# A change to a kernel

A Trainium2 kernel in raw Bass. Each change is traced through the code before it is run; then its result is given, and at the end why.

## The inputs

From the reference program:

~~~python
D_MODEL = 1024
BATCH = 1
SEQ = 256
DEPTH = 1
BRANCH_W = D_MODEL // 2
POOL_WINDOWS = (2, 4, 8, 16)
N_POOL_GROUPS = len(POOL_WINDOWS)
POOL_GROUP_W = BRANCH_W // N_POOL_GROUPS
DILATED_GROUPS = ((128, 1), (512, 4), (2048, 16))
N_ATT_GROUPS = len(DILATED_GROUPS)
HEAD_DIM = 64
HEADS_PER_GROUP = BRANCH_W // HEAD_DIM
N_ATT_HEADS = N_ATT_GROUPS * HEADS_PER_GROUP
QKV_W = N_ATT_HEADS * HEAD_DIM
Q_BLOCK = 128
NUM_BUCKETS = 32
MAX_DISTANCE = 1024
IN_W = 2 * BRANCH_W + 3 * QKV_W + BRANCH_W + 2 * D_MODEL
RMS_EPS = 1e-6
NEG_INF = -1e30
DEPTH_2 = 2
N_MIXERS = 2
N_CONV_LAYERS = (DEPTH_2 + N_MIXERS - 1) // N_MIXERS
N_ATTN_LAYERS = DEPTH_2 // N_MIXERS
CONV_WIDTH = 3
N_HEADS = 16
N_KV_HEADS = 4
HEAD_DIM_2 = D_MODEL // N_HEADS
GROUP = N_HEADS // N_KV_HEADS
WINDOW = 128
BLOCK = 128
NEG_INF_2 = -1e30
N_BUCKETS = 32
MAX_DISTANCE_2 = 128
PEER_HEADS = 8
N_KEYS = 128
N_EXPERTS = N_KEYS * N_KEYS
PEER_TOPK = 16
QUERY_DIM = 256
SUB_DIM = QUERY_DIM // 2
def setup_inputs(seed=0):
    out = dict(first_inputs(seed))
    for name, value in second_inputs(seed + 1).items():
        if name != "x":
            out[name + "_2"] = value
    return out
def setup_inputs(seed=0):
    import zlib
    import numpy as np
    out = dict(_drawn_inputs(seed))
    spreads = {}
    factors = {'b_gate': 8.0,
     'attn_norm_g_2': 8.0,
     'attn_sink_2': 8.0,
     'rel_bias_2': 8.0,
     'ffn_norm_g_2': 8.0,
     'peer_w_q_2': 3.716,
     'peer_subkeys_2': 3.732,
     'peer_u_2': 4.127,
     'peer_v_2': 3.7,
     'final_norm_g_2': 2.873}
    for name, (base, spread) in spreads.items():
        noise = np.random.default_rng([zlib.crc32(name.encode()), seed]).standard_normal(out[name].shape)
        drawn = base * np.exp(spread * noise) if base else spread * noise
        out[name] = __import__('jax').numpy.asarray(drawn.astype(out[name].dtype))
    for name, factor in factors.items():
        out[name] = (out[name] * factor).astype(out[name].dtype)
    return out
~~~

## The kernel

This version passes the check below. Parts that the changes do not touch are left out, as marked.

~~~python
from contextlib import ExitStack
import numpy as np
import concourse.bass as bass
from concourse import mybir
F32 = mybir.dt.float32
U32 = mybir.dt.uint32
ALU = mybir.AluOpType
ACT = mybir.ActivationFunctionType
AX_X = mybir.AxisListType.X
P = 128
SEQ = 256
D = 1024
TILES = SEQ // P
KC = D // P
# ... lines 15 to 17 left out
LOWEST = -3e38
UP = 2.0 ** 26
GUESS = float(0x5f3759df + 2 ** 30)
NEWTON = (3.0, 12.0, 768.0)
# ... lines 22 to 26 left out
HD = 64
# ... lines 28 to 37 left out
PEER_HEADS = 8
# ... lines 39 to 41 left out
UNITS = PEER_HEADS * TILES
GROUP = 2
RING = 8
RING_GROUPS = RING // GROUP
# ... lines 46 to 52 stand in the diff
QUERY_FILLS = (((0, 10), (1, 11), (2, 10)), ((0, 12), (2, 12), (1, 14)))
FREED_BY = {(0, 10): ("queries", 6), (1, 11): ("queries", 7), (2, 10): ("queries", 8),
            (0, 11): ("q2", 3), (2, 11): ("q2", 4), (1, 12): ("kv2", 4)}
KV_FILL, Q_FILLS, OUT_FILL = (1, 12), ((0, 11), (2, 11)), (1, 13)
MIXER_FILLS = (((0, 7), (1, 7)), ((1, 10), (2, 9)))
PARTS = ((0, 0), (0, 0), (1, 0), (2, 0), (3, 0), (0, 1), (1, 1), (2, 1), (3, 1))
NPARTS = len(PARTS)
PART_SLOTS = {2: (1, 2, 4, 5), 3: (15, 18, 19, 20), 4: (27, 29, 31, 33), 5: (42, 44, 46, 48), 6: (52, 54, 56, 58),
              7: (62, 64, 66, 68), 8: (71, 73, 75, 77)}
OUT_SLOTS = (7, 8, 9, 11, 12, 13, 16, 17)
QUERY_AT = {n: (part, m) for part, at_groups in PART_SLOTS.items() for m, n in enumerate(at_groups)}
QUERIES_OUT_AT = {at_groups[-1] + 1: part for part, at_groups in PART_SLOTS.items()}
KEYS_AT = {at_groups[-1] + 2: part for part, at_groups in PART_SLOTS.items()}
SCORES_OUT_AT = {at_groups[-1] + 3: part for part, at_groups in PART_SLOTS.items()}
RESIDUAL_AT, ROOT_AT, SCALED_AT, TURN_AT, TURNED_ACT_AT, TURNED_DVE_AT, CLEAR_AT = 29, 31, 33, 36, 37, 37, 40
TURN2_AT, TURNED2_AT, KV2_AT, KV2_OUT_AT, Q2_AT, Q2_OUT_AT = 83, 85, (86, 87, 89, 90), 92, ((94, 96, 98, 100), (103,)), 101
NORMS = [(0, 0), (0, 1), (1, 0), (2, 0), (1, 1), (2, 1), (3, 0), (3, 1), (4, 0), (4, 1), (5, 0), (5, 1), (6, 0), (6, 1)]
def landed_value(b, use):
    return 16 * sum(FILLS[b][:use + 1])
def done_value(b, use):
    return sum(1 for u in range(use + 1) if (b, u) not in FREED_BY)
def pair_value(layer, n, i=0):
    return layer * (UNITS * UNIT_GROUPS + SINGLES) + n + max(0, n - (UNITS * UNIT_GROUPS - SINGLES)) + i + 1
def step(norm, tile):
    return NORMS.index((norm, tile)) + 1
# ... lines 78 to 91 left out
def constants():
    c = np.zeros((P, C_ALL), np.float32)
    c[:, C_ID:C_ID + P] = np.eye(P)
    pos = np.arange(SEQ)
    for g in range(POOL_GROUPS):
        half = 1 << g
        count = np.minimum(pos + half - 1, SEQ - 1) - np.maximum(pos - half, 0) + 1
# ... lines 99 to 101 left out
def build(nc, A, out):
    with ExitStack() as ctx:
        def sb(name, shape, dt=F32):
            return ctx.enter_context(nc.sbuf_tensor(name, shape, dt))
        def sem(name):
            return ctx.enter_context(nc.semaphore(name))
        bias_rows1 = nc.dram_tensor("bias_rows1", [HEADS1, ROWS1], F32)
        bias_rows2 = nc.dram_tensor("bias_rows2", [HEADS2, REL], F32)
        ps = [ctx.enter_context(nc.psum_tensor(f"ps{i}", [P, 1024], F32)) for i in range(4)]
        psA, psB, psC, psD = ps
        wbuf = sb("wbuf", [P, 3, KC, 512])
        x = sb("x", [P, TILES, D])
        xn = sb("xn", [P, TILES, D])
        hT = sb("hT", [P, KC, SEQ])
        gain_row = sb("gain_row", [P, D])
        pf = sb("pf", [P, PF_ALL])
# ... lines 118 to 123 left out
        rinv = sb("rinv", [P, TILES])
# ... lines 125 to 129 left out
        def at(first, *shape):
            n = int(np.prod(shape))
            v = arena[:, first:first + n]
            if len(shape) == 2:
                v = v.rearrange("p (a b) -> p a b", a=shape[0])
            elif len(shape) == 3:
                v = v.rearrange("p (a b c) -> p a b c", a=shape[0], b=shape[1])
            return v
# ... lines 138 to 173 left out
        cT = at(7688, KC, SEQ)
# ... lines 175 to 178 left out
        scores = at(24320, TILES, 2 * PEER_HEADS, NKEYS)
# ... lines 180 to 200 left out
        w1 = at(24320, KC, 256)
        qT = at(18464, KC, SEQ)
        kT2 = at(20512, 2, SEQ)
        v2 = at(21024, TILES, 256)
        probT2 = at(21536, 2, 4 * P)
        prob2 = at(26368, 3, 2, BIAS2)
        zeros = at(28544, P)
        x_loaded = [sem(f"x_loaded{t}") for t in range(TILES)]
        const_loaded = sem("const_loaded")
        ident_loaded = sem("ident_loaded")
        param_loaded = sem("param_loaded")
        sinks_loaded = sem("sinks_loaded")
        rb_cleared = sem("rb_cleared")
        rb_loaded = sem("rb_loaded")
        pads_zero = sem("pads_zero")
        zeros_ready = sem("zeros_ready")
        rows_done = sem("rows_done")
        rows_copied = sem("rows_copied")
        rows_stored = sem("rows_stored")
        hank0_loaded = sem("hank0_loaded")
        hank4_loaded = sem("hank4_loaded")
        hT4_done = sem("hT4_done")
# ... lines 223 to 240 left out
        xn_done = sem("xn_done")
        tile_turned = sem("tile_turned")
# ... lines 243 to 287 left out
        scores_ready = sem("scores_ready")
# ... lines 289 to 313 left out
        def part_views(layer, part):
# ... lines 315 to 317 left out
            if part < 2 and layer:
                products, keyed = psA[:, 0:512], psA[:, 512:1024]
            else:
                products, keyed = psC[:, buf * 512:(buf + 1) * 512], psD[:, buf * 512:(buf + 1) * 512]
# ... lines 322 to 327 left out
        def _(sp):
# ... lines 329 to 331 left out
            sp.dma_start(pf[:], A["pf"]).then_inc(param_loaded, 16)
            def load_heads(i, b, first):
                sp.wait_ge(chunk_done[b], ONE + i)
                for g in range(NG):
                    at_col = i * P + first + g * 512
                    to = first_landed[g] if i == 0 and b == 0 else w_landed[b]
                    sp.dma_start(wbuf[:, b, :, g * P:(g + 1) * P], w_in[:, :, at_col:at_col + P]).then_inc(to, 16)
# ... lines 339 to 347 left out
            def load(b, use, src):
                if (b, use - 1) in FREED_BY:
                    reader, count = FREED_BY[b, use - 1]
                    sp.wait_ge({"queries": queries_done, "q2": q2_done, "kv2": kv2_done}[reader], count)
                else:
                    sp.wait_ge(chunk_done[b], ONE + done_value(b, use - 1))
                sp.dma_start(wbuf[:, b], src).then_inc(w_landed[b], 16)
# ... lines 355 to 371 left out
            sp.wait_ge(xn_done, step(1, 1))
            sp.dma_start(subk, A["subk"][0].rearrange("p (c n) -> p c n", c=16)).then_inc(subk_loaded, 16)
            sp.dma_start(gain_row[:], A["ffn_norm_g_2"][0].partition_broadcast(P)).then_inc(gain_loaded, 16)
# ... lines 375 to 388 left out
            sp.wait_ge(xn_done, step(3, 1))
            sp.dma_start(gain_row[:], A["ffn_norm_g_2"][1].partition_broadcast(P)).then_inc(gain_loaded, 16)
# ... lines 391 to 400 left out
            sp.wait_ge(xn_done, step(5, 1))
            sp.dma_start(gain_row[:], A["final_norm_g_2"].partition_broadcast(P)).then_inc(gain_loaded, 16)
            sp.wait_ge(xn_done, step(6, 0))
            sp.dma_start(out[0:P], xn[:, 0]).then_inc(out_stored, 16)
            sp.wait_ge(xn_half, 2)
            sp.dma_start(out[P:2 * P, 0:512], xn[:, 1, 0:512]).then_inc(out_stored, 16)
            sp.wait_ge(xn_done, step(6, 1))
            sp.dma_start(out[P:2 * P, 512:D], xn[:, 1, 512:D]).then_inc(out_stored, 16)
            sp.wait_ge(out_stored, 48)
        @block.gpsimd
        def _(pool):
# ... lines 412 to 436 left out
            def gathers(layer):
# ... lines 438 to 442 left out
                for unit in range(UNITS * layer, UNITS * (layer + 1)):
                    pool.wait_ge(expert_ready, unit + layer + (1 if unit == UNITS * layer else 2))
                    for g in range(UNIT_GROUPS):
                        if unit == UNITS * layer and g == UNIT_GROUPS // 2:
                            pool.wait_ge(expert_ready, unit + layer + 2)
                        if unit == UNITS and g == RING_GROUPS - 1:
                            pool.wait_ge(max2_done, 2 * HEADS2)
                        for e in range(g * GROUP, (g + 1) * GROUP):
                            pool.wait_ge(ring_free, unit * TOPK + e + 1)
                            pool.sem_inc(pool_waited, 1)
                            pool.indirect_dma_start(ring[:, e % RING], None, A["peer_uv"],
                                                    bass.IndirectOffsetOnAxis(ap=expert[:, unit % 2, e:e + 1], axis=0))\
# ... lines 455 to 461 left out
        def _(act):
            def norm(k, t):
                nc.scalar.activation(xn[:, t], x[:, t], ACT.Square, accum_out=sumsq[:, t:t + 1]).then_inc(sumsq_done, 1)
            def norm_in_halves(layer):
                act.wait_ge(x_half, layer + 1)
                nc.scalar.activation(xn[:, 1, 0:512], x[:, 1, 0:512], ACT.Square, accum_out=small[:, 56:57]).then_inc(sumsq_half, 1)
                act.wait_ge(x_added, (6, 10)[layer])
                nc.scalar.activation(xn[:, 1, 512:D], x[:, 1, 512:D], ACT.Square, accum_out=sumsq[:, 1:2]).then_inc(sumsq_done, 1)
            def turned_out(n, t, gain):
                act.wait_ge(tile_turned, 2 * n + t + 1)
                src, to = tile_columns(n, t), slice(t * P, (t + 1) * P)
                into = hT if n else raw
# ... lines 474 to 480 stand in the diff
            norm(0, 0)
            act.wait_ge(param_loaded, 16)
            for t in range(TILES):
                turned_out(0, t, PF_NORM)
# ... lines 485 to 487 left out
            nc.scalar.activation(row1[0:HEADS1, :], psC[0:HEADS1, 0:ROWS1], ACT.Copy).then_inc(rows_copied, 1)
            nc.scalar.activation(row2[0:HEADS2], psD[0:HEADS2, 0:REL], ACT.Copy).then_inc(rows_copied, 1)
            for i in range(PAIRS1):
                if i:
                    act.wait_ge(chunk_done[0], ONE + i + 1)
                    act.wait_ge(sc1_done, 4 * i)
                    nc.scalar.activation(q1.rearrange("p g (r a) -> p g r a", r=CLASSES),
                                         by_class(psA[:, 0:NG * SEQ].rearrange("p (g t) -> p g t", g=NG)), ACT.Copy,
                                         scale=HD ** -0.5).then_inc(q1_copied, 1)
                act.wait_ge(chunk_done[1], ONE + i + 1)
                nc.scalar.activation(k1.rearrange("p g (r a) -> p g r a", r=CLASSES),
                                     by_class(psB[:, 0:NG * SEQ].rearrange("p (g t) -> p g t", g=NG)), ACT.Copy)\
                    .then_inc(k1_copied, 1)
                for u in range(4):
# ... lines 502 to 504 left out
                    nc.scalar.activation(prob1[:, u], bank1(u)[:, 0:ATT1], ACT.Exp, bias=small[:, u:u + 1], scale=-1.0,
# ... lines 506 to 510 left out
                halves = psB[:].rearrange("p (t c) -> p t c", t=TILES)
# ... lines 512 to 514 left out
                nc.scalar.activation(v1[upper, :, 2 * P:3 * P], halves[upper, :, P:2 * P], ACT.Copy).then_inc(v1_copied, 1)
            for n, (b, src, dst) in enumerate(((1, psB, sig_a), (2, psC, sig_b))):
                act.wait_ge(chunk_done[b], ONE + 5)
                nc.scalar.activation(dst, src[:], ACT.Sigmoid).then_inc(sig_done, 1)
            for j in range(2):
                act.wait_ge(merged_done, j) if j else act.wait_ge(gates_done, 2)
                for n, (b, src, dst) in ((1, (1, psB, sig_b)), (0, (0, psA, sig_a))):
                    act.wait_ge(chunk_done[b], ONE + 6 + j)
                    for m in range(4):
                        bias = pf[:, PF_BG + 8 * n + 4 * j + m:PF_BG + 8 * n + 4 * j + m + 1]
                        last = nc.scalar.activation(dst[:, m * SEQ:(m + 1) * SEQ], src[:, m * SEQ:(m + 1) * SEQ],
                                                    ACT.Sigmoid, bias=bias)
                    last.then_inc(merge_sig, 1)
            for t in range(TILES):
                act.wait_ge(x_added, t + 1)
                norm(1, t)
                act.wait_ge(xn_done, step(1, t))
                norm(2, t)
                turned_out(1, t, PF_CONV)
            for j in range(2):
# ... lines 535 to 537 left out
                nc.scalar.activation(gate_c, (psB, psD)[j][:], ACT.Copy).then_inc(gc_copied, 1)
            def softmax_exp(unit):
                act.wait_ge(topk_done, unit + (ONE + 1))
                nc.scalar.activation(gate_e, sel_v, ACT.Exp, bias=small[:, 8:9], accum_out=small[:, 9:10]).then_inc(gate_exp, 1)
            def queries_out(layer, part):
# ... lines 543 to 546 left out
                    act.wait_ge(keys_done, q - 1)
                nc.scalar.activation(turned, products, ACT.Copy).then_inc(pq_copied, 1)
            def scores_out(layer, part):
# ... lines 550 to 556 stand in the diff
                nc.scalar.activation(kT2[:, :, to], psA[:, 0:2 * P].rearrange("p (c t) -> p c t", c=2), ACT.Copy).then_inc(k2_copied, 1)
            def values_out(t):
                act.wait_ge(kv2_done, 2 * t + 2)
                nc.scalar.activation(v2[:, t], psA[:, 512:768], ACT.Copy).then_inc(v2_copied, 1)
            def peer(layer):
                base = UNITS * layer
                def mix(unit, g):
                    n = (unit - base) * UNIT_GROUPS + g
                    b, e0 = unit % 2, g * GROUP
# ... lines 566 to 568 left out
                    if g == 0:
                        act.wait_ge(gate_ready, unit + 1)
                    for e in range(e0, e0 + GROUP):
                        last = nc.scalar.activation(coef[:, b, e:e + 1], act_e[:, b, e:e + 1], ACT.Copy, scale=gate[:, b, e:e + 1])
                    last.then_inc(coef_done, 1)
                    act.wait_ge(coef_done, layer * (UNITS * UNIT_GROUPS - SINGLES) + n + 1)
                    act.wait_ge(ring_free, unit * TOPK + e0 + GROUP)
                    for e in range(e0, e0 + GROUP):
                        nc.scalar.activation(diag[:, e % RING], ident, ACT.Copy, scale=coef[:, b, e:e + 1]).then_inc(diag_done, 1)
                def gate_diagonals(unit):
                    for i in range(SINGLES * GROUP):
                        e = TOPK - SINGLES * GROUP + i
                        last = nc.scalar.activation(gate_diag[:, i], ident, ACT.Copy, scale=gate[:, unit % 2, e:e + 1])
                    last.then_inc(gate_spread, 1)
                def mix_single(unit, e):
# ... lines 584 to 588 left out
                    act.wait_ge(ring_free, unit * TOPK + e + 1)
                    nc.scalar.activation(diag[:, e % RING], gate_diag[:, e - (TOPK - SINGLES * GROUP)], ACT.Copy, scale=act_e[:, b, e:e + 1])\
                        .then_inc(diag_done, 1)
                for n in range(UNITS * UNIT_GROUPS):
# ... lines 593 to 605 left out
                    if n == RESIDUAL_AT:
                        act.wait_ge(x_added, (4, 8)[layer])
                        norm(3 + 2 * layer, 1)
                    if n == TURNED_ACT_AT:
                        turned_out((2, 4)[layer], 1, None)
                    if v == PEER_HEADS and g == 5:
                        act.wait_ge(x_added, (5, 9)[layer])
                        norm((4, 6)[layer], 0)
                    if layer == 0 and n == TURNED2_AT:
                        turned_out(3, 0, PF_ATT)
                    if layer == 0 and n == KV2_OUT_AT:
                        keys_out(0)
                        values_out(0)
                norm_in_halves(layer)
# ... lines 620 to 627 stand in the diff
            softmax_exp(0)
            queries_out(0, 2)
            scores_out(0, 2)
            peer(0)
            turned_out(3, 1, PF_ATT)
            keys_out(1)
            def attend(t):
                def copy_probs(n):
# ... lines 636 to 638 left out
                    nc.scalar.activation(probT2[:, n % 2], psD[:, 0:512], ACT.Copy).then_inc(probT2_copied, 1)
                def exp(n, a):
                    at_col = 2 * (n % 4) + a
                    act.wait_ge(max2_done, 2 * n + a + 1)
                    nc.scalar.activation(prob2[:, n % 3, a], prob2[:, n % 3, a], ACT.Exp, scale=-1.0,
                                         bias=small[:, 16 + at_col:17 + at_col],
                                         accum_out=small[:, 24 + at_col:25 + at_col]).then_inc(exp2_done, 1)
                for p in range(8 + 2):
# ... lines 647 to 649 left out
                        values_out(1)
                    if p < 8:
                        exp(8 * t + p, 0)
# ... lines 653 to 660 stand in the diff
            softmax_exp(UNITS)
            attend(1)
            peer(1)
        @block.tensor
        def _(pe):
            mm = nc.tensor.matmul
            def turn(n, t, src, halves=False):
                for c in range(KC):
                    if halves and c == KC // 2:
                        pe.wait_ge(xn_done, step(4, 1))
                    last = nc.tensor.transpose(tile_columns(n, t)[:, c], src[:, t, c * P:(c + 1) * P], ident)
                last.then_inc(tile_turned, 1)
            def turned_in(n, t):
                pe.wait_ge(tile_turned_act, 2 * n + t + 1)
                pe.wait_ge(tile_turned_dve, 2 * n + t + 1)
            def tile_product(dst, b, m, t):
                for k in range(KC):
# ... lines 678 to 691 stand in the diff
                    last.then_inc(mixer_out, 1)
            def columns(dst, b, use, src=hT, k0=0, k1=KC, count=True):
                pe.wait_ge(w_landed[b], landed_value(b, use))
                for m in range(4):
                    for k in range(k0, k1):
                        last = mm(dst[:, m * SEQ:(m + 1) * SEQ], wbuf[:, b, k, m * P:(m + 1) * P], src[:, k - k0],
                                  start=(k == k0), stop=(k == k1 - 1))
                if count:
                    last.then_inc(chunk_done[b], 1)
            pe.wait_ge(ones_ready, 1)
            for _ in range(16):
                mm(psD[:, 0:P], ones, ones, start=True, stop=True)
            pe.wait_ge(ident_loaded, 16)
            for t in range(TILES):
                pe.wait_ge(x_loaded[t], 16)
                turn(0, t, x)
            for t in range(TILES):
                turned_in(0, t)
            def project(dst, b, i):
                pe.wait_ge(w_landed[b], landed_value(b, i))
                for g in range(NG):
                    for k in range(KC):
                        last = mm(dst[:, g * SEQ:(g + 1) * SEQ], wbuf[:, b, k, g * P:(g + 1) * P], hT[:, k],
                                  start=(k == 0), stop=(k == KC - 1))
                last.then_inc(chunk_done[b], 1)
            def first_queries():
                for g in range(NG):
# ... lines 719 to 722 left out
                    if g == 1:
                        pe.wait_ge(xn_done, step(0, 1))
# ... lines 725 to 761 left out
            def times_v(i, u):
# ... lines 763 to 765 left out
                for kt in range(2):
                    mm(out_of, probT1[:, u, kt], v1[:, kt, a * HD:a * HD + HD], start=(kt == 0), stop=False,
                       skip_group_check=True)
                for r in range(2):
                    last = mm(out_of[r * CLASS:(r + 1) * CLASS], probT1[:, u, 2, r * CLASS:(r + 1) * CLASS],
                              v1[:, t, (1 + r) * P + a * HD:(1 + r) * P + a * HD + HD], start=False, stop=True,
                              skip_group_check=True)
# ... lines 773 to 852 left out
            pe.wait_ge(xn_done, step(2, 0))
# ... lines 854 to 858 left out
            pe.wait_ge(xn_done, step(2, 1))
# ... lines 860 to 881 left out
            def queries(layer, part, m):
                c, t = PARTS[part]
# ... lines 884 to 886 left out
                first, count = (2 * part, 2) if part < 2 else (0, 4)
                if m == first and q > 1:
                    pe.wait_ge(pq_copied, q - 1)
                for k in range(KC):
                    last = mm(products[:, m - first], w[:, k, m * P:(m + 1) * P], hT[:, k, t * P:(t + 1) * P],
                              start=(k == 0), stop=(k == KC - 1))
                return last, m == first + count - 1
            def keys(layer, part):
                c, t = PARTS[part]
                q = NPARTS * layer + part
                _, turned, keyed, _ = part_views(layer, part)
                first, count = (2 * part, 2) if part < 2 else (0, 4)
                pe.wait_ge(pq_copied, q + 1)
                if q > 1:
                    pe.wait_ge(scores_ready, q if part == 1 else q - 1)
                elif q:
                    pe.wait_ge(scores_ready, q)
                pe.wait_ge(subk_loaded, 16 * (layer + 1))
                for m in range(count):
                    last = mm(keyed[:, m], turned[:, m], subk[:, 4 * c + first + m], start=True, stop=True)
                last.then_inc(keys_done, 1)
            def clear(t):
                pe.wait_ge(zeros_ready, 1)
                for j in range(2):
                    mm(ps[t][:, j * 512:(j + 1) * 512], zeros, xn[:, 0, 0:512], start=True, stop=False, skip_group_check=True)
            def tile_keys(t, c):
                b = KV_FILL[0]
                last = None
                for k in range(KC):
                    last = mm(psA[:, c * P:(c + 1) * P], wbuf[:, b, k, c * P:(c + 1) * P], hT[:, k, t * P:(t + 1) * P],
                              start=(k == 0), stop=(k == KC - 1))
                if c == 1:
                    last.then_inc(kv2_done, 1)
            def tile_values(t, first=0, end=KC):
                b = KV_FILL[0]
                for k in range(first, end):
                    last = mm(psA[:, 512:768], hT[:, k, t * P:(t + 1) * P], wbuf[:, b, k, 256:512], start=(k == 0), stop=(k == KC - 1))
                if end == KC:
                    last.then_inc(kv2_done, 1)
            def tile_queries(dst, t, c, j, first=0, end=KC):
                b, use = Q_FILLS[c]
                pe.wait_ge(w_landed[b], landed_value(b, use))
                for k in range(first, end):
                    last = mm(dst[:, j * P:(j + 1) * P], wbuf[:, b, k, j * P:(j + 1) * P], hT[:, k, t * P:(t + 1) * P], start=(k == 0), stop=(k == KC - 1))
                if j == 3 and end == KC:
                    last.then_inc(q2_done, 1)
            def out_step(t, j, p):
# ... lines 934 to 937 left out
                return mm(ps[t][:, j * 512:(j + 1) * 512], hT[:, p, t * P:(t + 1) * P], w[:, p], start=(p == 0), stop=(p == KC - 1),
                          skip_group_check=True)
            def attend(t):
                def scores_of(n):
# ... lines 942 to 944 left out
                    for a in range(2):
                        rows = slice(a * HD, (a + 1) * HD)
                        last = mm(bank2(n, a)[:, 0:SEQ], qT[rows, p, t * P:(t + 1) * P], kT2[rows, p // 4], start=True, stop=True,
                                  skip_group_check=True)
# ... lines 949 to 957 left out
                def times_v(n):
# ... lines 959 to 961 left out
                    for a in range(2):
                        kv = 2 * (n % 8 // 4) + a
                        for kt in range(2):
                            last = mm(psD[a * HD:(a + 1) * HD, 512:512 + P], v2[:, kt, kv * HD:(kv + 1) * HD],
                                      probT2[:, n % 2, (2 * a + kt) * P:(2 * a + kt + 1) * P], start=(kt == 0), stop=(kt == 1),
                                      skip_group_check=True)
# ... lines 968 to 988 left out
            def peer(layer):
                base = UNITS * layer
                def weighted(unit, t, g):
                    n = unit * UNIT_GROUPS + g
                    for e in range(g * GROUP, (g + 1) * GROUP):
                        pe.wait_ge(diag_done, unit * TOPK + e + 1)
                        for s in range(2):
                            last = mm(ps[t][:, s * 512:(s + 1) * 512], diag[:, e % RING],
                                      ring[:, e % RING, D + s * 512:D + (s + 1) * 512],
                                      start=False, stop=False, skip_group_check=True)
                            if n - base * UNIT_GROUPS == UNITS * UNIT_GROUPS - 1 and e == TOPK - 1 and s == 0:
                                last.then_inc(out_half, 1)
                        last.then_inc(ring_free, 1)
                for n in range(UNITS * UNIT_GROUPS):
                    v, g = n // UNIT_GROUPS, n % UNIT_GROUPS
                    weighted(base + v, v // PEER_HEADS, g)
                    if n in QUERY_AT and (layer or QUERY_AT[n][0] > 2):
                        if QUERY_AT[n] == (5, 0):
                            turned_in((2, 4)[layer], 1)
# ... lines 1008 to 1010 left out
                    if layer and n in OUT_SLOTS:
                        j, first = OUT_SLOTS.index(n) // 4, OUT_SLOTS.index(n) % 4 * 2
# ... lines 1013 to 1017 left out
                        out_step(1, j, first)
                        last = out_step(1, j, first + 1)
                        if first == 6:
                            last.then_inc(out2_done if j else chunk_done[OUT_FILL[0]], 1)
                    if n == TURN_AT:
                        pe.wait_ge(x_added, (4, 8)[layer])
                        pe.wait_ge(xn_done, step(3 + 2 * layer, 1))
                        turn((2, 4)[layer], 1, xn)
                    if n == CLEAR_AT:
                        turned_in((2, 4)[layer], 1)
                        clear(1)
                    if layer == 0:
                        if n == TURN2_AT:
                            pe.wait_ge(xn_done, step(4, 0))
                            turn(3, 0, xn)
                        if n == KV2_AT[0]:
                            pe.wait_ge(w_landed[KV_FILL[0]], landed_value(*KV_FILL))
                            turned_in(3, 0)
# ... lines 1036 to 1041 left out
                        for c in range(2):
                            if n in Q2_AT[c]:
                                tile_queries(psC[:, c * 512:(c + 1) * 512], 0, c, Q2_AT[c].index(n))
            def query_part(layer, part, m):
                last, ends = queries(layer, part, m)
                if ends:
# ... lines 1048 to 1061 stand in the diff
            clear(0)
            keys(0, 1)
            for m in range(4):
                query_part(0, 2, m)
            keys(0, 2)
            peer(0)
            for j in (1, 2):
                tile_queries(psC[:, 512:1024], 0, 1, j)
            tile_queries(psC[:, 512:1024], 0, 1, 3, 0, 2)
            pe.wait_ge(xn_half, 1)
            turn(3, 1, xn, halves=True)
            tile_queries(psC[:, 512:1024], 0, 1, 3, 2, KC)
            turned_in(3, 1)
            pe.wait_ge(v2_copied, 1)
            tile_keys(1, 0)
            tile_keys(1, 1)
            pe.wait_ge(edges_zero, 1)
            pe.wait_ge(q2_copied, 2)
# ... lines 1080 to 1095 stand in the diff
            query_part(1, 1, 3)
            keys(1, 1)
            pe.wait_ge(q2_copied, 4)
            attend(1)
            pe.wait_ge(att2_copied, 16)
            pe.wait_ge(scores_ready, NPARTS + 2)
            clear(0)
            peer(1)
        @block.vector
        def _(dve):
            class Chain:
                first, n = 0, 0
                def link(self, ins):
                    self.n += 1
                    ins.then_inc(dve_step, 1)
                    dve.wait_ge(dve_step, self.first + self.n)
                def loop(self, i, per):
                    self.before, self.first, self.n, self.per = self.first + self.n, i * per + (self.first + self.n), 0, per
                def end(self, times):
                    assert self.n == self.per, self.n
                    self.first, self.n = self.before + times * self.per, 0
            chain = Chain()
            link = chain.link
            def root_of(k, t, halves=None):
                m, y, z = meansq[:, t:t + 1], root[:, t:t + 1], rinv[:, t:t + 1]
                if halves is None:
                    dve.wait_ge(sumsq_done, step(k, t))
                    link(nc.vector.tensor_scalar(m, sumsq[:, t:t + 1], -UP / D, -UP * EPS, ALU.mult, ALU.add))
                else:
                    dve.wait_ge(sumsq_half, halves + 1)
                    link(nc.vector.tensor_scalar(small[:, 57:58], small[:, 56:57], -UP / D, -UP * EPS, ALU.mult, ALU.add))
                    dve.wait_ge(sumsq_done, step(k, t))
                    link(nc.vector.scalar_tensor_tensor(out=m, in0=sumsq[:, t:t + 1], scalar=-UP / D, in1=small[:, 57:58],
                                                        op0=ALU.mult, op1=ALU.add))
                link(nc.vector.tensor_scalar(y.bitcast(U32), m.bitcast(U32), 1, None, ALU.logical_shift_right))
                link(nc.vector.tensor_scalar(y.bitcast(U32), y.bitcast(U32), -1.0, GUESS, ALU.mult, ALU.add))
                for n, three in enumerate(NEWTON):
                    to = z if n == len(NEWTON) - 1 else y
                    link(nc.vector.scalar_tensor_tensor(out=z, in0=y, scalar=m, in1=y, op0=ALU.mult, op1=ALU.mult))
                    link(nc.vector.scalar_tensor_tensor(out=to, in0=z, scalar=three, in1=y, op0=ALU.add, op1=ALU.mult))
            def scaled(t, gains, dst, halves=None):
                z = rinv[:, t:t + 1]
                if dst is None:
                    nc.vector.tensor_scalar(row_diag[:, t], ident, z, None, ALU.mult).then_inc(xn_done, 1)
                    return
                if gains is not None:
                    dve.wait_ge(gain_loaded, 16 * gains)
                for part in (slice(0, D),) if halves is None else (slice(0, 512), slice(512, D)):
                    if gains is None:
                        last = nc.vector.tensor_scalar(dst[:, t, part], x[:, t, part], z, None, ALU.mult)
                    else:
                        last = nc.vector.scalar_tensor_tensor(out=dst[:, t, part], in0=x[:, t, part], scalar=z, in1=gain_row[:, part],
                                                              op0=ALU.mult, op1=ALU.mult)
                    if part.stop < D:
                        last.then_inc(xn_half, 1)
                last.then_inc(xn_done, 1)
            def norm(k, t, gains, dst, halves=None):
                root_of(k, t, halves)
                scaled(t, gains, dst, halves)
            def turned_out(n, t, gain):
                dve.wait_ge(tile_turned, 2 * n + t + 1)
                src, to = tile_columns(n, t), slice(t * P, (t + 1) * P)
# ... lines 1158 to 1163 stand in the diff
                last.then_inc(tile_turned_dve, 1)
            def residual(n, t):
                if t == 0:
                    dve.wait_ge(mixer_out, n + 1)
                elif n < 2:
# ... lines 1169 to 1173 left out
                nc.vector.tensor_tensor(x[:, t], ps[t][:], x[:, t], ALU.add).then_inc(x_added, 1)
            nc.vector.memset(ones, 1.0).then_inc(ones_ready, 1)
            dve.wait_ge(param_loaded, 16)
            for t in range(TILES):
                turned_out(0, t, PF_NORM)
# ... lines 1179 to 1184 left out
            link(nc.vector.tensor_copy(root_row, psD[:, 512:512 + SEQ]))
            nc.vector.tensor_tensor(hT[:], raw, root_row.unsqueeze(1).to_broadcast([P, KC, SEQ]), ALU.mult).then_inc(hT_scaled, 1)
# ... lines 1187 to 1207 left out
            def row_max(i, u):
                t, a = u // 2, u % 2
                dve.wait_ge(sc1_done, 4 * i + 2 * t + 2)
                nc.vector.tensor_tensor_reduce(out=bank1(u)[:, 0:ATT1], in0=bank1(u)[:, 0:ATT1], in1=bias1[:, t, 2 * i + a],
                                               scale=-1.0, scalar=-LOWEST, op0=ALU.add, op1=ALU.min,
# ... lines 1213 to 1219 left out
            def output(i, u):
# ... lines 1221 to 1223 left out
                nc.vector.tensor_scalar(att1[:, t, i * P + a * HD:i * P + a * HD + HD], bank1(u)[:, ATT1:ATT1 + HD],
                                        small[:, 10 + u:11 + u], None, ALU.mult).then_inc(att1_done, 1)
# ... lines 1226 to 1233 left out
                output(i, 3)
            for i in range(PAIRS1):
                if i:
                    attended(i - 1, psA)
                for u in range(4):
                    row_max(i, u)
            nc.vector.memset(zeros, 0.0).then_inc(zeros_ready, 1)
            attended(PAIRS1 - 1, psB)
            dve.wait_ge(pads_zero, 1)
            dve.wait_ge(chunk_done[0], ONE + 5)
            link(nc.vector.tensor_copy(uT[:, :, PAD:PAD + SEQ], psA[:].rearrange("p (g t) -> p g t", g=4)))
            def window(dst, src, g, lo, hi, shift):
                left = 1 if shift == 0 else shift
                link(nc.vector.tensor_tensor(dst[:, g:4, PAD + lo:PAD + hi], src[:, g:4, PAD + lo - left:PAD + hi - left],
                                             src[:, g:4, PAD + lo + shift:PAD + hi + shift], ALU.add))
# ... lines 1249 to 1253 left out
            for g in range(4):
                last = nc.vector.tensor_tensor(pooled[:, g], sums[g][:, g, PAD:PAD + SEQ], inv_count[:, g], ALU.mult)
# ... lines 1256 to 1258 left out
            nc.vector.tensor_tensor(gate_a, psB[:], sig_a, ALU.mult).then_inc(gates_done, 1)
            dve.wait_ge(sig_done, 2)
            nc.vector.tensor_tensor(gate_b, psC[:], sig_b, ALU.mult).then_inc(gates_done, 1)
            dve.wait_ge(gates_done, 2)
            dve.wait_ge(att1_turned, 1)
            nc.vector.tensor_tensor(ybT.rearrange("p m (a q) -> p m a q", q=CLASSES),
                                    psD[:].rearrange("p (m q a) -> p m a q", m=4, q=CLASSES),
                                    gate_b.rearrange("p (m a q) -> p m a q", m=4, q=CLASSES), ALU.mult).then_inc(yb_done, 1)
# ... lines 1267 to 1280 left out
            for t in range(TILES):
                residual(0, t)
                norm(1, t, 1, x)
                dve.wait_ge(xn_done, step(1, t))
# ... lines 1285 to 1305 left out
            def peer(layer, attend=None):
# ... lines 1307 to 1334 left out
                def topk_pairs():
                    top16(lambda p, r: sel_v[:, 8 * r:8 * r + 8], lambda p, r: sel_p[:, 8 * r:8 * r + 8], lambda p: cand, 1)
                    nc.vector.tensor_scalar(small[:, 8:9], sel_v[:, 0:1], -1.0, None, ALU.mult).then_inc(topk_done, 1)
# ... lines 1338 to 1358 left out
                def first_largest():
                    nc.vector.tensor_scalar(small[:, 8:9], sel_v[:, 0:1], -1.0, None, ALU.mult).then_inc(topk_done, 1)
# ... lines 1361 to 1367 left out
                def topk_experts(v):
                    unit = base + v
# ... lines 1370 to 1375 left out
                    if v > 1 or layer:
                        dve.wait_ge(ring_free, RING + (unit - 1) * TOPK)
                    nc.vector.tensor_tensor(expert[:, unit % 2], key_ij[:, 0], key_ij[:, 1], ALU.add).then_inc(expert_ready, 1)
                def gates(v):
                    unit = base + v
                    dve.wait_ge(gate_exp, unit + 1)
                    link(nc.vector.reciprocal(small[:, 14:15], small[:, 9:10]))
                    nc.vector.tensor_scalar(gate[:, unit % 2], gate_e, small[:, 14:15], None, ALU.mult).then_inc(gate_ready, 1)
                def dots(v, g):
                    unit = base + v
                    for e in range(g * GROUP, (g + 1) * GROUP):
                        dve.wait_ge(landed[e % RING], 16 * (unit * (TOPK // RING) + e // RING + 1))
                        last = nc.vector.tensor_tensor_reduce(out=ring[:, e % RING, 0:D], in0=xn[:, v // PEER_HEADS],
                                                              in1=ring[:, e % RING, 0:D], scale=1.0, scalar=0.0,
                                                              op0=ALU.mult, op1=ALU.add,
                                                              accum_out=dot[:, unit % 2, e:e + 1])
# ... lines 1392 to 1394 left out
                def tile_out():
                    dve.wait_ge(ring_free, RING + TOPK * (base + PEER_HEADS))
                    nc.vector.tensor_tensor(x[:, 0], psA[:], x[:, 0], ALU.add).then_inc(x_added, 1)
                base = UNITS * layer
                def scores_of(v):
                    head, t = v % PEER_HEADS, v // PEER_HEADS
                    part = head if v < 2 else PARTS.index((head // 2, t))
# ... lines 1402 to 1411 stand in the diff
                if layer:
# ... lines 1413 to 1421 stand in the diff
                for n in range(UNITS * UNIT_GROUPS):
                    v, g = n // UNIT_GROUPS, n % UNIT_GROUPS
                    later = v < UNITS - 1
# ... lines 1425 to 1436 left out
                    if v == PEER_HEADS and g == 5:
# ... lines 1438 to 1440 left out
                    if n == PEER_HEADS * UNIT_GROUPS + 7:
                        root_of((4, 6)[layer], 0)
                    if n == PEER_HEADS * UNIT_GROUPS + 9:
                        scaled(0, (None, 4)[layer], xn)
                    if n == RESIDUAL_AT:
                        residual(1 + layer, 1)
                    if n == ROOT_AT:
# ... lines 1448 to 1462 left out
            def queries2_out(t, c, src):
                dve.wait_ge(q2_done, 2 * t + c + 1)
                rows = src[:, c * 512:(c + 1) * 512].rearrange("p (j t) -> p j t", j=4)
                nc.vector.tensor_scalar(qT[:, 4 * c:4 * c + 4, t * P:(t + 1) * P], rows[:, :, ::-1], HD ** -0.5, None, ALU.mult)\
                    .then_inc(q2_copied, 1)
            def attend(t):
# ... lines 1469 to 1478 left out
                def normalise(n):
                    first = 2 * (n % 4)
# ... lines 1481 to 1486 left out
                def heads_out(n):
                    dve.wait_ge(av2_done, n + 1)
                    nc.vector.tensor_copy(hT[:, n % 8, t * P:(t + 1) * P], psD[:, 512:512 + P][:, ::-1]).then_inc(att2_copied, 1)
# ... lines 1490 to 1501 left out
            queries2_out(0, 1, psC)
# ... lines 1503 to 1512 left out
def kernel(**inputs):
# ... lines 1514 to 1519 left out
    arrays = {n: raw(n) for n in ("x", "w_in", "rel_bias", "w_pool", "w_proj_a", "w_proj_b", "w_out", "final_gain",
                                  "conv_w_in_2", "conv_w_out_2", "attn_sink_2",
                                  "rel_bias_2", "ffn_norm_g_2", "peer_w_q_2", "final_norm_g_2")}
    arrays["peer_uv"] = np.concatenate([raw("peer_u_2"), raw("peer_v_2")], axis=2).reshape(2 * EXPERTS, 2 * D)
    qkv, wo = raw("attn_w_qkv_2")[0], raw("attn_w_o_2")[0]
    by_pairs = qkv[:, :D].reshape(D, 2, 2, 4, HD).transpose(0, 1, 3, 2, 4).reshape(D, D)
    arrays["attn_w_qkv_2"] = np.concatenate([by_pairs, qkv[:, D:]], axis=1)
# ... lines 1527 to 1533 stand in the diff
    aps = {n: nc.dram_tensor(f"in_{n}", a.shape, mybir.dt.from_np(a.dtype), kind="ExternalInput").ap()
           for n, a in arrays.items()}
    out = nc.dram_tensor("out", (SEQ, D), F32, kind="ExternalOutput").ap()
# ... lines 1537 to 1539 left out
~~~

## The check

Each version is built for the chip and then run in the instruction-level simulator with its race detector on. The run must end, and the outputs must be finite and agree with the reference within bounds. A version can fail by a data race, a semaphore race, a deadlock, NaN or inf, wrong values, a read of memory that it has not written, or a refusal by the build. The simulator fills memory that was never written with NaN and refuses most reads of bytes that still belong to an earlier tile.

## Change 1, to the kernel above

~~~diff
--- before.py
+++ after.py
@@ -46,7 +46,8 @@
 UNIT_GROUPS = TOPK // GROUP
 SINGLES = 2
 PF_NORM, PF_CONV, PF_ATT, PF_POOL, PF_BG, PF_CW = 0, 8, 16, 24, 28, 44
-PF_ALL = 68
+PF_FFN = 68
+PF_ALL = 84
 C_ID, C_INV, C_IOTA = 0, 128, 1152
 C_ALL = 1168
 FILLS = ([0] + [3] * 3 + [1] * 9, [3] * 4 + [1] * 11, [3] * 4 + [1] + [2] * 2 + [1] * 6)
@@ -474,7 +475,7 @@
                 if gain is None:
                     last = nc.scalar.activation(into[:, 0:4, to], src[:, 0:4], ACT.Copy)
                 else:
-                    for c in range(4):
+                    for c in range(3 if n in (2, 4) else 4):
                         last = nc.scalar.activation(into[:, c, to], src[:, c], ACT.Copy, scale=pf[:, gain + c:gain + c + 1])
                 last.then_inc(tile_turned_act, 1)
             act.wait_ge(x_loaded[0], 16)
@@ -550,7 +551,11 @@
                 q = NPARTS * layer + part
                 _, _, keyed, kept = part_views(layer, part)
                 act.wait_ge(keys_done, q + 1)
-                nc.scalar.activation(kept, keyed, ACT.Copy).then_inc(scores_ready, 1)
+                if PARTS[part][1] == 0:
+                    act.wait_ge(xn_done, step(3 + 2 * layer, 0))
+                    nc.scalar.activation(kept, keyed, ACT.Copy, scale=rinv[:, 0:1]).then_inc(scores_ready, 1)
+                else:
+                    nc.scalar.activation(kept, keyed, ACT.Copy).then_inc(scores_ready, 1)
             def keys_out(t):
                 to = slice(t * P, (t + 1) * P)
                 act.wait_ge(kv2_done, 2 * t + 1)
@@ -620,8 +625,8 @@
                 if layer == 0:
                     nc.scalar.activation(small[:, 60:61], ident[:, 0:1], ACT.Exp)
             act.wait_ge(x_added, 3)
+            turned_out(2, 0, PF_FFN)
             norm(3, 0)
-            turned_out(2, 0, None)
             for part in range(2):
                 queries_out(0, part)
                 scores_out(0, part)
@@ -653,8 +658,8 @@
                         exp(8 * t + p, 1)
             attend(0)
             act.wait_ge(x_added, 7)
+            turned_out(4, 0, PF_FFN + KC)
             norm(5, 0)
-            turned_out(4, 0, None)
             for part in range(2):
                 queries_out(1, part)
                 scores_out(1, part)
@@ -678,14 +683,16 @@
                     last = mm(dst[:, m * SEQ + t * P:m * SEQ + (t + 1) * P], wbuf[:, b, k, m * P:(m + 1) * P],
                               hT[:, k, t * P:(t + 1) * P], start=(k == 0), stop=(k == KC - 1))
                 return last
-            def mixer(n, t, j, src, halves=None):
+            def mixer(n, t, j, src, halves=None, first=0, count=KC):
                 b, use = MIXER_FILLS[n][j]
                 pe.wait_ge(w_landed[b], landed_value(b, use))
-                for k in range(KC):
+                for k in range(first, first + count):
                     if halves is not None and k in (0, KC // 2):
                         pe.wait_ge(halves, 1 if k == 0 else 2)
                     last = mm(ps[t][:, j * 512:(j + 1) * 512], src[:, k, t * P:(t + 1) * P], wbuf[:, b, k],
-                              start=(k == 0), stop=(k == KC - 1))
+                              start=(k == 0), stop=(k == KC - 1), skip_group_check=count < KC)
+                if first + count < KC:
+                    return
                 if t == 1:
                     last.then_inc(chunk_done[b], 1)
                 elif j == 1:
@@ -1048,14 +1055,15 @@
                     last.then_inc(queries_done, 1)
             mixer(1, 0, 0, cT, conv_done)
             mixer(1, 0, 1, cT, conv_done)
-            mixer(1, 1, 0, cT)
+            mixer(1, 1, 0, cT, None, 0, 2)
             pe.wait_ge(x_added, 3)
-            pe.wait_ge(xn_done, step(3, 0))
-            turn(2, 0, xn)
+            turn(2, 0, x)
+            mixer(1, 1, 0, cT, None, 2, 1)
             turned_in(2, 0)
             query_part(0, 0, 0)
             query_part(0, 0, 1)
             keys(0, 0)
+            mixer(1, 1, 0, cT, None, 3, 5)
             mixer(1, 1, 1, cT)
             query_part(0, 1, 2)
             query_part(0, 1, 3)
@@ -1080,16 +1088,16 @@
             pe.wait_ge(k2_copied, 2)
             attend(0)
             pe.wait_ge(probT2_copied, 8)
-            for j in range(3):
-                tile_queries(psD[:, 0:512], 1, 0, j)
+            tile_queries(psD[:, 0:512], 1, 0, 0, 0, 5)
             pe.wait_ge(x_added, 7)
-            pe.wait_ge(xn_done, step(5, 0))
-            turn(4, 0, xn)
-            tile_queries(psD[:, 0:512], 1, 0, 3)
+            turn(4, 0, x)
+            tile_queries(psD[:, 0:512], 1, 0, 0, 5, KC)
             turned_in(4, 0)
             query_part(1, 0, 0)
             query_part(1, 0, 1)
             keys(1, 0)
+            for j in range(1, 4):
+                tile_queries(psD[:, 0:512], 1, 0, j)
             for j in range(4):
                 tile_queries(psD[:, 512:1024], 1, 1, j)
             query_part(1, 1, 2)
@@ -1158,6 +1166,10 @@
                 into = hT if n else raw
                 if gain is None:
                     last = nc.vector.tensor_copy(into[:, 4:8, to], src[:, 4:8])
+                elif n in (2, 4):
+                    for part in (slice(3, 4), slice(4, 8)):
+                        gains = pf[:, gain + part.start:gain + part.stop].unsqueeze(2).to_broadcast([P, part.stop - part.start, P])
+                        last = nc.vector.tensor_tensor(into[:, part, to], src[:, part], gains, ALU.mult)
                 else:
                     for c in range(4, 8):
                         last = nc.vector.tensor_scalar(into[:, c, to], src[:, c], pf[:, gain + c:gain + c + 1], None, ALU.mult)
@@ -1402,10 +1414,8 @@
                     dve.wait_ge(scores_ready, NPARTS * layer + part + 1)
                     apart()
                 residual(1 + layer, 0)
+                turned_out((2, 4)[layer], 0, PF_FFN + KC * layer)
                 norm(3 + 2 * layer, 0, 2 + layer, xn)
-                turned_out((2, 4)[layer], 0, None)
-                if layer:
-                    queries2_out(1, 0, psD)
                 scores_of(0)
                 topk_keys(0)
                 topk_grid()
@@ -1413,9 +1423,11 @@
                     dve.wait_ge(ring_free, RING + (base - 1) * TOPK)
                 first_experts(0)
                 if layer:
-                    queries2_out(1, 1, psD)
+                    queries2_out(1, 0, psD)
                 first_experts(1)
                 first_largest()
+                if layer:
+                    queries2_out(1, 1, psD)
                 if layer:
                     attend(1)
                 gates(0)
@@ -1527,7 +1539,7 @@
     arrays["attn_w_o_2"] = np.ascontiguousarray(wo.reshape(2, 2, 4, HD, D).transpose(0, 2, 1, 3, 4).reshape(D, D))
     arrays["subk"] = np.ascontiguousarray(raw("peer_subkeys_2").transpose(0, 4, 1, 2, 3).reshape(2, P, 16 * NKEYS))
     arrays["pf"] = np.concatenate([feature_columns(raw(n)) for n in (
-        "norm_gain", "conv_norm_g_2", "attn_norm_g_2", "pool_scale", "b_gate", "conv_w_2")], axis=1)
+        "norm_gain", "conv_norm_g_2", "attn_norm_g_2", "pool_scale", "b_gate", "conv_w_2", "ffn_norm_g_2")], axis=1)
     arrays["const"] = constants()
     arrays["bucket"] = bucket_table()
     nc = bacc.Bacc("TRN2", target_bir_lowering=False, num_devices=1)
~~~

### Trace

1. The diff, in order.
- `PF_FFN = 68`, `PF_ALL = 84`: `pf` grows by 16 fp32 columns.
- ACT `turned_out`: chunks 0..2 for n in (2, 4) with a gain.
- `scores_out`: tile 0 waits on `xn_done` and scales by `rinv[:, 0:1]`.
- ACT: `turned_out(2, 0, PF_FFN)` and `turned_out(4, 0, PF_FFN + KC)` now precede their norms.
- `mixer` takes `first` and `count`.
- PE layer 0: turns `x` instead of `xn`, drops the wait on `step(3, 0)`, and splits `mixer(1, 1, 0)` into 2+1+5.
- PE layer 1: turns `x`, drops the wait on `step(5, 0)`, reorders `tile_queries` into psD.
- DVE `turned_out`: chunks 3 and 4..7 by `tensor_tensor`.
- DVE `peer`: `turned_out` before `norm`; `queries2_out` calls moved.
- Host: `pf` gains `ffn_norm_g_2`.

2. Widths of `pf`. The offsets are 0, 8, 16, 24, 28, 44; conv_w fills 24 columns, to 68. The two layers of `ffn_norm_g_2` are 2 * 1024 / 128 = 16 columns, 68..83, matching 84. Layer 1 uses `PF_FFN + KC` = 76. The array is loaded by one DMA, on `param_loaded`, which ACT and DVE both waited for before `turned_out(0, t)`. The growth is 64 bytes per partition.

3. Is the algebra kept? `queries` puts query features on partitions, and `keys` uses `turned[:, m]` as the stationary operand, so `keyed` has tokens on partitions. Gain acts before the linear products; the token's `rinv` may act after them. `scale=rinv[:, 0:1]` is a [P, 1] SBUF operand, which ScalarE takes. Tile 1 still turns the normalised `xn` with gain None, so its scores need no scale.

4. Does `rinv[:, 0]` hold the right value for each tile 0 part? `step(3, 0)` = 7 and `step(5, 0)` = 11; `scaled` increments after the last `link` of `root_of`. The tile 0 parts are 0, 1, 2, 3, 4; part 3 leaves at n = 23 and part 4 at n = 36. The next writer, `root_of((4, 6)[layer], 0)`, is at n = 71, after the `sumsq_done` of ACT's `norm` at n = 69, behind those scores in ACT's strict FIFO. The value stands.

5. Do the new ACT waits form a cycle? ACT runs `turned_out(2, 0)`, `norm(3, 0)`, `queries_out(0, 0)`, then `scores_out(0, 0)`, which needs `xn_done` 7. DVE reaches that from `sumsq_done`, already issued by ACT, and the gain row. PE needs only `x_added` 3 for the turn. No cycle appears in printed lines. SP's order for fills (0, 10) and (1, 11) is left out, so the effect of the later `chunk_done[1]` there cannot be settled.

6. The split mixer. Calls (0,2), (2,1), (3,5) cover k = 0..7; start is at k = 0, stop at k = 7; only the third passes `first + count < KC`, so `chunk_done[1]` still rises once. Could the turn in between clear psB bank 0? An eight-chunk fp32 turn fills 1024 columns, two whole banks. In the old order psB bank 0 already held `mixer(1, 1, 0)` before that same turn, so `tile_columns(2, 0)` is elsewhere. Products and keys of part 0 use psC and psD. The accumulation survives.

7. Chunk split of `turned_out(2, 0)`. ACT reads `src[:, c]` for c = 0, 1, 2; DVE reads `src[:, slice(3, 4)]` then `src[:, 4:8]`. A chunk is 128 fp32 = 512 bytes, so a 2048-byte bank holds four: chunks 0..3 are one bank and 4..7 the next, if `tile_columns`, whose body is left out, is laid out in column order, as a 1024-column PSUM tensor of eight chunks would suggest. The old 4/4 split kept each engine in its own bank. Is there an order between ACT's chunks 0..2 and DVE's chunk 3? Both wait only `tile_turned >= 5`; then each increments its own semaphore, `tile_turned_act` or `tile_turned_dve`. Nothing orders them. The Trainium skill's page on PSUM states that two different engines on one bank and quadrant collide, ScalarE read against VectorE read included, even at disjoint columns. On that layout this is a bank conflict. The same happens for `turned_out(4, 0)`.

8. Removed wait on `xn_done, step(3, 0)`. Which later PE instructions leaned on it? `turn` now reads `x`, covered by `x_added` 3. Next on PE: `mixer(1, 1, 0, cT, None, 2, 1)`, `turned_in(2, 0)`, `query_part(0, 0, ·)`, `keys(0, 0)`, the other mixers, `query_part(0, 1, 2)`, `query_part(0, 1, 3)`, then `clear(0)`. `clear` issues `mm(ps[t]..., zeros, xn[:, 0, 0:512], ...)`: a real read of `xn[:, 0]`.

9. Who writes `xn[:, 0]` then? ACT's `norm(3, 0)` writes squares there; DVE's `scaled(0, 2, xn)` writes the normalised row, raising `xn_done` to 7. What does PE know before `clear(0)`? `turned_in` gives `tile_turned_dve` 5, raised before DVE starts `norm`. `keys(0, 0)` gives `pq_copied` 1, which ACT raises after issuing its square, and `subk_loaded` 16, whose DMA follows `step(1, 1)`. `query_part(0, 1, 2)` has q = 1, so `q > 1` is false and there is no `pq_copied` wait. `keys(0, 1)`, which waits `scores_ready` 1 and would carry the DVE write through `scores_out`, comes after `clear(0)`. `zeros_ready` is old. In the other direction, DVE's write waits `sumsq_done` and `gain_loaded`, never PE. The omitted lines in `queries` are not visible; the printed chain carries no `xn_done` 7. The DVE write and PE read are unordered.

10. Layer 1's same removal. `clear(0)` there follows `pe.wait_ge(scores_ready, NPARTS + 2)` = 11, and `scores_out(1, 0)` waited `step(5, 0)`. That one closes.

11. Layer 1 queries. `tile_queries` for j = 0 is split 0..5 and 5..8, start and stop correct; j = 1..3 follow `keys(1, 0)`, j = 3 raising `q2_done`. DVE takes `queries2_out(1, 0)` and `(1, 1)` before `attend(1)`, and PE waits `q2_copied` 4 before its own. Parts 0 and 1 of layer 1 use psA, so psD is undisturbed by them.

12. The DVE `tensor_tensor` has one PSUM input and `pf` in SBUF with a zero-step broadcast, legal for VectorE; output is fp32 in SBUF.

13. Weighing: arithmetic, counts and widths hold. Two kinds of unordered pair remain: ACT and DVE reading one bank in `turned_out(2, 0)`, met first, and again in `turned_out(4, 0)`; and layer 0's `clear(0)` reading `xn[:, 0, 0:512]` against DVE's `scaled`. Both are the same class, and the second rests on printed lines alone. The forecast is a data race.

Verdict before the run: it fails with a data race (chance of passing: 5 in 100).

### Result

The version failed with a data race.

~~~text
PsumBankConflict: PSUM bank conflict (core 0): Activation READ(ps3) and the earlier DVE READ(ps3) both use PSUM bank 6, partitions 0-31, and nothing orders them: the earlier instruction is DVE instruction #226 and engine Activation is only synchronized with DVE instructions through #225.
Prior Instruction I-10229 : DVE TensorTensor wait:S[tile_turned]>=5 out=[dt.float32@hT_set+768:[[2048, 128], [1, 128]]] in=[dt.float32@ps3_set+384:[[1024, 128], [1, 128]], dt.float32@pf_set+71:[[84, 128], [1, 1], [0, 128]]] op=AluOpType.mult 
Current Instruction I-2978 : ACT Activation wait:S[tile_turned]>=5 out=[dt.float32@hT_set:[[2048, 128], [1, 128]]] in=[dt.float32@ps3_set:[[1024, 128], [1, 128]], 0, dt.float32@pf_set+68:[[84, 128], [1, 1]], 0] func=ActivationFunctionType.Copy 
~~~

## Trying a fix

Step 7 found this: Activation reads chunk 0 of `ps3`, DVE #226 reads chunk 3 at +384, both in bank 6, with DVE known only through #225. Chunks must split 4/4 again, for n = 4 too. Step 9's unordered `xn[:, 0]` read in layer 0's `clear(0)` needs its wait.

~~~diff
--- before.py
+++ after.py
@@ -476,5 +476,5 @@
                     last = nc.scalar.activation(into[:, 0:4, to], src[:, 0:4], ACT.Copy)
                 else:
-                    for c in range(3 if n in (2, 4) else 4):
+                    for c in range(4):
                         last = nc.scalar.activation(into[:, c, to], src[:, c], ACT.Copy, scale=pf[:, gain + c:gain + c + 1])
                 last.then_inc(tile_turned_act, 1)
@@ -1068,4 +1068,5 @@
             query_part(0, 1, 2)
             query_part(0, 1, 3)
+            pe.wait_ge(xn_done, step(3, 0))
             clear(0)
             keys(0, 1)
@@ -1168,5 +1169,5 @@
                     last = nc.vector.tensor_copy(into[:, 4:8, to], src[:, 4:8])
                 elif n in (2, 4):
-                    for part in (slice(3, 4), slice(4, 8)):
+                    for part in (slice(4, 8),):
                         gains = pf[:, gain + part.start:gain + part.stop].unsqueeze(2).to_broadcast([P, part.stop - part.start, P])
                         last = nc.vector.tensor_tensor(into[:, part, to], src[:, part], gains, ALU.mult)
~~~

ACT then reads only columns 0..511 of the turned tile and DVE only 512..1023, one bank each, and all eight chunks stay written once. The new wait for `xn_done` 7 needs only ACT's square, the gain row and DVE's own chain, so no cycle shows. Semaphore counts do not change. The main risk is a fault hidden behind the first one, likely in the left-out order of SP's weight loads against the later `chunk_done[1]`. Chance of passing: 80 in 100.

The patched version passed the check.

The run confirms the 4/4 split together with the new wait; the patched version was not run on a chip. The bank fault is cured, and the 3/5 division of chunks is given up. No run tested the `xn_done` wait alone: "unordered" for `clear(0)` rests on left-out lines of `queries`. That wait keeps `clear(0)` from overlapping `scaled`. It does not need "only" ACT, the gain row and DVE: DVE's `turned_out` also awaits PE's turn, issued earlier.

## Why change 1 failed

The deciding rule is the Trainium skill's page on PSUM: two different engines must not access one bank and quadrant at the same time, and a read against a read at disjoint columns counts. Waiting on the same producer does not order the two readers. Before the change the 4/4 split protected these lines, since it gave each engine a bank of its own.

A chip can be harmed too, when the two reads overlap in time: the page measures `PSUM_COLLISION`, status 1004 and mostly wrong data for colliding readers.

The trace in hindsight. The forecast was right. Step 7 decided it, and the message bears out the layout that it assumed for the left-out `tile_columns` at n = 2.

Step 13 is false in "the second rests on printed lines alone". That path runs through `queries`, three of whose lines are left out, as step 9 itself says. Step 9 is false in "never PE": DVE's `turned_out(2, 0)` waits for PE's turn before `scaled` writes. That turn is issued before `clear(0)`, so it orders nothing between the pair.

The read of `xn[:, 0, 0:512]` by layer 0's `clear(0)` against DVE's `scaled` is likely a second race, but no run showed it. The patched version orders the pair with `pe.wait_ge(xn_done, step(3, 0))`, and its pass does not tell whether the wait was needed.

"The same happens for `turned_out(4, 0)`" in step 7 still rests on the left-out layout, and no message showed it. Step 5 left SP's fill order open; the patched version, which keeps the later `chunk_done[1]`, ran to its end.

To carry over. When a change moves a chunk of a PSUM tensor from one engine to another, convert the chunk edges to 2048-byte banks and check that no bank is left with two engines on the same 32-partition quadrant whose accesses nothing orders. A wait on the same producer is not such an order.
